# MoE expert weight streaming, hidden-feature layout and last-pair drain

A Trainium2 kernel in raw Bass, reviewed for correctness before it was run.

## The reference

~~~python
import math
import jax
import jax.numpy as jnp
from jax import lax
import numpy as np
D_MODEL = 2048
BATCH = 1
SEQ = 256
DEPTH = 1
CHUNK = 64
N_META = 16
CONV_WIDTH = D_MODEL // 2
CONV_GROUPS = 8
CONV_KERNEL = 31
HEAD_DIM = 128
N_DELTA_HEADS = (D_MODEL // 2) // HEAD_DIM
DELTA_WIDTH = N_DELTA_HEADS * HEAD_DIM
SHORT_CONV = 4
MIX_WIDTH = CONV_WIDTH + DELTA_WIDTH
N_GROUPS = 4
EXPERTS_PER_GROUP = 8
N_EXPERTS = N_GROUPS * EXPERTS_PER_GROUP
TOP_K = 2
D_EXPERT = 512
EPS = 1e-6
IN_COLS = 2 * CONV_WIDTH + 4 * DELTA_WIDTH + 2 * N_DELTA_HEADS
kernel_name = 'hybrid_conformer_deltanet_hmoe'
def rmsnorm(x, g):
    xf = x.astype(jnp.float32)
    y = xf * lax.rsqrt(jnp.mean(xf * xf, axis=-1, keepdims=True) + EPS)
    return (y * g.astype(jnp.float32)).astype(x.dtype)
def causal_depthwise_conv(x, w):
    k = w.shape[0]
    xp = jnp.pad(x, ((0, 0), (k - 1, 0), (0, 0)))
    return lax.conv_general_dilated(
        xp, w[:, None, :].astype(x.dtype), window_strides=(1,), padding='VALID',
        dimension_numbers=('NWC', 'WIO', 'NWC'), feature_group_count=x.shape[-1])
def split_in_proj(p):
    c, dl, h = CONV_WIDTH, DELTA_WIDTH, N_DELTA_HEADS
    idx = [c, 2 * c, 2 * c + 3 * dl, 2 * c + 4 * dl, 2 * c + 4 * dl + h]
    return jnp.split(p, idx, axis=-1)
def conformer_conv(glu_a, glu_b, w_dw, b_dw, ln_g, ln_b):
    y = glu_a * jax.nn.sigmoid(glu_b)
    y = causal_depthwise_conv(y, w_dw) + b_dw.astype(y.dtype)
    b_, l_, _ = y.shape
    yg = y.reshape(b_, l_, CONV_GROUPS, CONV_WIDTH // CONV_GROUPS).astype(jnp.float32)
    mu = jnp.mean(yg, axis=-1, keepdims=True)
    var = jnp.mean(jnp.square(yg - mu), axis=-1, keepdims=True)
    yg = (yg - mu) * lax.rsqrt(var + EPS)
    y = yg.reshape(b_, l_, CONV_WIDTH) * ln_g.astype(jnp.float32) + ln_b.astype(jnp.float32)
    return jax.nn.silu(y).astype(glu_a.dtype)
def chunk_gated_delta_rule(q, k, v, beta, g):
    b_, l_, h_, d_ = q.shape
    pad = (-l_) % CHUNK
    def prep(t):
        t = jnp.pad(t, ((0, 0), (pad, 0)) + ((0, 0),) * (t.ndim - 2))
        t = t.reshape((b_, -1, CHUNK) + t.shape[2:])
        return jnp.moveaxis(t, 3, 2)
    q, k, v, beta, g = prep(q), prep(k), prep(v), prep(beta), prep(g)
    gc = jnp.cumsum(g, axis=-1)
    incl = jnp.tril(jnp.ones((CHUNK, CHUNK), dtype=bool))
    strict = jnp.tril(jnp.ones((CHUNK, CHUNK), dtype=bool), -1)
    decay = jnp.exp(jnp.where(incl, gc[..., :, None] - gc[..., None, :], -jnp.inf))
    kb = k * beta[..., None]
    vb = v * beta[..., None]
    m = jnp.einsum('bnhid,bnhjd->bnhij', kb, k) * decay
    a_mat = jnp.where(strict, m, 0.0) + jnp.eye(CHUNK, dtype=jnp.float32)
    rhs = jnp.concatenate([vb, kb * jnp.exp(gc)[..., None]], axis=-1)
    sol = lax.linalg.triangular_solve(a_mat, rhs, left_side=True, lower=True, unit_diagonal=True)
    u, w = sol[..., :d_], sol[..., d_:]
    intra = jnp.einsum('bnhid,bnhjd->bnhij', q, k) * decay
    q_dec = q * jnp.exp(gc)[..., None]
    k_dec = k * jnp.exp(gc[..., -1:] - gc)[..., None]
    g_last = jnp.exp(gc[..., -1])
    xs = tuple(jnp.moveaxis(t, 1, 0) for t in (u, w, q_dec, k_dec, intra, g_last))
    def step(s, inp):
        u_c, w_c, qd_c, kd_c, intra_c, gl_c = inp
        v_new = u_c - jnp.einsum('bhcd,bhde->bhce', w_c, s)
        o_c = jnp.einsum('bhcd,bhde->bhce', qd_c, s) + jnp.einsum('bhij,bhje->bhie', intra_c, v_new)
        s = s * gl_c[..., None, None] + jnp.einsum('bhcd,bhce->bhde', kd_c, v_new)
        return s, o_c
    s0 = jnp.zeros((b_, h_, d_, d_), jnp.float32)
    _, o = lax.scan(step, s0, xs)
    o = jnp.transpose(o, (1, 0, 3, 2, 4)).reshape(b_, -1, h_, d_)
    return o[:, pad:]
def gated_deltanet(qkv, z, beta_logit, decay_logit, sc_w, a_log, dt_bias, norm_g):
    b_, l_, _ = qkv.shape
    qkv = jax.nn.silu(causal_depthwise_conv(qkv, sc_w))
    q, k, v = (t.reshape(b_, l_, N_DELTA_HEADS, HEAD_DIM).astype(jnp.float32)
               for t in jnp.split(qkv, 3, axis=-1))
    q = q * lax.rsqrt(jnp.sum(q * q, axis=-1, keepdims=True) + EPS) * (HEAD_DIM ** -0.5)
    k = k * lax.rsqrt(jnp.sum(k * k, axis=-1, keepdims=True) + EPS)
    beta = jax.nn.sigmoid(beta_logit.astype(jnp.float32))
    g = -jnp.exp(a_log.astype(jnp.float32)) * jax.nn.softplus(
        decay_logit.astype(jnp.float32) + dt_bias.astype(jnp.float32))
    o = chunk_gated_delta_rule(q, k, v, beta, g)
    o = o * lax.rsqrt(jnp.mean(o * o, axis=-1, keepdims=True) + EPS) * norm_g.astype(jnp.float32)
    o = o * jax.nn.silu(z.reshape(b_, l_, N_DELTA_HEADS, HEAD_DIM).astype(jnp.float32))
    return o.reshape(b_, l_, DELTA_WIDTH).astype(z.dtype)
def hier_moe(u, w_group, b_group, w_router, b_router, w_gate, w_up, w_down):
    b_, l_, d_ = u.shape
    t = u.reshape(-1, d_)
    glog = (t @ w_group).astype(jnp.float32) + b_group.astype(jnp.float32)
    gprob = jax.nn.softmax(glog, axis=-1)
    gsel = jnp.argmax(glog, axis=-1)
    p_group = jnp.take_along_axis(gprob, gsel[:, None], axis=-1)
    elog = ((t @ w_router).astype(jnp.float32) + b_router.astype(jnp.float32)).reshape(
        -1, N_GROUPS, EXPERTS_PER_GROUP)
    elog_sel = jnp.take_along_axis(elog, gsel[:, None, None], axis=1)[:, 0]
    top_v, top_i = lax.top_k(elog_sel, TOP_K)
    w_k = jax.nn.softmax(top_v, axis=-1) * p_group
    within = jnp.sum(jax.nn.one_hot(top_i, EXPERTS_PER_GROUP, dtype=jnp.float32) * w_k[..., None], axis=1)
    comb = jax.nn.one_hot(gsel, N_GROUPS, dtype=jnp.float32)[:, :, None] * within[:, None, :]
    comb = comb.reshape(-1, N_EXPERTS).astype(t.dtype)
    out = jnp.zeros_like(t)
    for gi in range(N_GROUPS):
        sl = slice(gi * EXPERTS_PER_GROUP, (gi + 1) * EXPERTS_PER_GROUP)
        hg = jnp.einsum('nd,edf->nef', t, w_gate[sl])
        hu = jnp.einsum('nd,edf->nef', t, w_up[sl])
        hid = jax.nn.silu(hg) * hu * comb[:, sl, None]
        out = out + jnp.einsum('nef,efd->nd', hid, w_down[sl])
    return out.reshape(b_, l_, d_)
def setup_inputs(seed: int = 0) -> dict:
    key = jax.random.key(seed)
    ks = jax.random.split(key, 24)
    f32 = jnp.float32
    def nrm(k, shape, scale):
        return jax.random.normal(k, shape, f32) * scale
    dt = jnp.exp(jax.random.uniform(ks[9], (DEPTH, N_DELTA_HEADS), f32, math.log(1e-3), math.log(1e-1)))
    return {
        'x': nrm(ks[0], (BATCH, SEQ, D_MODEL), 1.0),
        'meta': nrm(ks[1], (N_META, D_MODEL), 1.0),
        'attn_norm': 1.0 + nrm(ks[2], (DEPTH, D_MODEL), 0.02),
        'w_in': nrm(ks[3], (DEPTH, D_MODEL, IN_COLS), D_MODEL ** -0.5),
        'conv_dw_w': nrm(ks[4], (DEPTH, CONV_KERNEL, CONV_WIDTH), CONV_KERNEL ** -0.5),
        'conv_dw_b': nrm(ks[5], (DEPTH, CONV_WIDTH), 0.02),
        'conv_ln_g': 1.0 + nrm(ks[6], (DEPTH, CONV_WIDTH), 0.02),
        'conv_ln_b': nrm(ks[7], (DEPTH, CONV_WIDTH), 0.02),
        'short_conv_w': nrm(ks[8], (DEPTH, SHORT_CONV, 3 * DELTA_WIDTH), SHORT_CONV ** -0.5),
        'a_log': jnp.log(jax.random.uniform(ks[10], (DEPTH, N_DELTA_HEADS), f32, 1.0, 16.0)),
        'dt_bias': dt + jnp.log(-jnp.expm1(-dt)),
        'delta_norm_g': 1.0 + nrm(ks[11], (DEPTH, HEAD_DIM), 0.02),
        'w_out': nrm(ks[12], (DEPTH, MIX_WIDTH, D_MODEL), MIX_WIDTH ** -0.5),
        'ffn_norm': 1.0 + nrm(ks[13], (DEPTH, D_MODEL), 0.02),
        'w_group': nrm(ks[14], (DEPTH, D_MODEL, N_GROUPS), D_MODEL ** -0.5),
        'b_group': nrm(ks[15], (DEPTH, N_GROUPS), 0.01),
        'w_router': nrm(ks[16], (DEPTH, D_MODEL, N_EXPERTS), D_MODEL ** -0.5),
        'b_router': nrm(ks[17], (DEPTH, N_EXPERTS), 0.01),
        'w_gate': nrm(ks[18], (DEPTH, N_EXPERTS, D_MODEL, D_EXPERT), D_MODEL ** -0.5),
        'w_up': nrm(ks[19], (DEPTH, N_EXPERTS, D_MODEL, D_EXPERT), D_MODEL ** -0.5),
        'w_down': nrm(ks[20], (DEPTH, N_EXPERTS, D_EXPERT, D_MODEL), D_EXPERT ** -0.5),
        'final_norm': 1.0 + nrm(ks[21], (D_MODEL,), 0.02),
    }
def reference(x, meta, attn_norm, w_in, conv_dw_w, conv_dw_b, conv_ln_g, conv_ln_b,
              short_conv_w, a_log, dt_bias, delta_norm_g, w_out, ffn_norm, w_group,
              b_group, w_router, b_router, w_gate, w_up, w_down, final_norm):
    b_ = x.shape[0]
    meta_b = jnp.broadcast_to(meta[None].astype(x.dtype), (b_, N_META, D_MODEL))
    h = jnp.concatenate([meta_b, x], axis=1)
    for l in range(DEPTH):
        u = rmsnorm(h, attn_norm[l])
        glu_a, glu_b, qkv, z, beta_logit, decay_logit = split_in_proj(u @ w_in[l])
        y_conv = conformer_conv(glu_a, glu_b, conv_dw_w[l], conv_dw_b[l], conv_ln_g[l], conv_ln_b[l])
        y_delta = gated_deltanet(qkv, z, beta_logit, decay_logit, short_conv_w[l],
                                 a_log[l], dt_bias[l], delta_norm_g[l])
        h = h + jnp.concatenate([y_conv, y_delta], axis=-1) @ w_out[l]
        u = rmsnorm(h, ffn_norm[l])
        h = h + hier_moe(u, w_group[l], b_group[l], w_router[l], b_router[l],
                         w_gate[l], w_up[l], w_down[l])
    return rmsnorm(h, final_norm)[:, N_META:]
_drawn_inputs = setup_inputs
def setup_inputs(seed=0):
    import zlib
    import numpy as np
    out = dict(_drawn_inputs(seed))
    spreads = {}
    factors = {'attn_norm': 3.403,
     'conv_ln_g': 12.531,
     'conv_ln_b': 24.536,
     'delta_norm_g': 3.714,
     'ffn_norm': 2.875,
     'b_group': 177.141,
     'b_router': 5.294,
     'final_norm': 21.144,
     'conv_dw_b': 3.368}
    for name, (base, spread) in spreads.items():
        noise = np.random.default_rng([zlib.crc32(name.encode()), seed]).standard_normal(out[name].shape)
        drawn = base * np.exp(spread * noise) if base else spread * noise
        out[name] = jnp.asarray(drawn.astype(out[name].dtype))
    for name, factor in factors.items():
        out[name] = (out[name] * factor).astype(out[name].dtype)
    return out
~~~

## The kernel before

This version passed the check below.

Parts that the change does not touch are left out, as marked.

~~~python
from contextlib import ExitStack
import concourse.bass as bass
import numpy as np
from concourse import mybir
F32 = mybir.dt.float32
I32 = mybir.dt.int32
U32 = mybir.dt.uint32
ALU = mybir.AluOpType
ACT = mybir.ActivationFunctionType
AX = mybir.AxisListType.X
P = 128
D = 2048
KD = D // P
META = 16
SEQ = 256
TT = SEQ // P
T = META + SEQ
HD = 128
NH = 8
CW = 1024
TAPS = 31
SHORT = 4
QKV = 3 * NH
NG = 4
EPG = 8
NE = NG * EPG
FE = 512
KF = FE // P
CAP = 64
EPS = 1e-6
NEG = 3e38
SLOTS = 12
SLOT = 2048
BIG = 4096
BANK = 512
PAIRS = NE // 2
HISTORY = TAPS - 1 - META
C_ID, C_UP, C_LOW, C_SUP, C_ONE, C_I64, C_I32, C_FOLD = 0, 128, 256, 384, 512, 640, 704, 736
C_FOLD4 = 736 + 36
C_END = C_FOLD4 + 16
LEVELS = [1, 2, 4, 8, 16, 32, 64]
CHUNKS = [(0, META), (META, P), (META + P, P)]
GROUPS = [(c, hh) for hh in range(2) for c in range(3)]
# ... lines 44 to 80 left out
HALVES = (slice(0, CAP), slice(CAP, P))
A_BANKS, Y_BANKS, X_BANKS = (3, 7), (4, 2), (6, 5)
JOIN = len(LEVELS) - 1
PE_AT, ACT_AT, DVE_AT, POOL_AT = (delta_counts(e) for e in ("pe", "act", "dve", "pool"))
FIRST_COLUMN = {"a": 0, "b": CW, "c": 2 * CW, "z": 2 * CW + QKV * P}
BLOCKS = [("b", 0), ("a", 0)]
# ... lines 87 to 103 left out
TILES = tile_order()
LAST_C = [max(n for n, tl in enumerate(TILES) if tl[0] == "c" and tl[1] % 8 // 4 == hh) for hh in range(2)]
LAST_V = [max(n for n, tl in enumerate(TILES) if tl[0] == "c" and tl[1] // 4 == 4 + hh) for hh in range(2)]
C_ORDER = [tl[1] for tl in TILES if tl[0] == "c"]
TILES_THROUGH = [1 + max(n for n, tl in enumerate(TILES) if tl[2] == b) for b in range(len(BLOCKS))]
K_ORDER = list(range(8, 16)) + list(range(8))
FREED = [1 if s % 4 == 3 else len(BLOCKS) // 3 + 1 for s in range(SLOTS)]
SLOT_USES = len(BLOCKS) // 3 + 1
def loads_through(b):
    return sum(2 if BLOCKS[i][0] == "ba" else 1 for i in range(b % 3, b + 1, 3))
N_FIRST, N_ROWS, N_LATER = 2, 8, 10
PAUSE_AFTER = [{"turn": 1}] + [{"turn": 1, "decay": 1, "a1": 1, "apply": 1}] * 2
# ... lines 116 to 125 left out
STEP_SLOTS = step_slots()
DELTA_EVENTS = delta_events("pe", 2)
FIRST_STEP = LAST_V[0] + 2
def unused(kind, channel):
    return META - SHORT + 1 if kind == "c" and channel < NH else 0
SQUARES_AFTER = 7
WARM = 7
UT_BY_DVE, UT_BY_ACT = (0, 1, "meta", 4, 2, 6), (3, 5, 7)
def at_dve(i):
    return UT_BY_DVE.index(i)
GATHER_FIRST = (5, 6, 4, 7)
SCALED_BY_ACT, STORE_ORDER = (4, 5), (0, 1, 2, 3, 4, 6, 5, 7)
SCATTER_BANKS, LAST_SCATTER_BANKS = (2, 7, 5, 6), (2, 7, 0, 1)
DOWN_BANKS, LAST_DOWN_BANKS = (3, 4), (5, 6)
TAPS_BEFORE = 11
TAPS_BETWEEN = 2
def hybrid_kernel(nc, x, meta, attn_norm, w_in, conv_dw_w, conv_dw_b, conv_ln_g, conv_ln_b, short_conv_w,
                  a_log, dt_bias, delta_norm_g, w_out, ffn_norm, w_group, b_group, w_router, b_router,
                  w_gate, w_up, w_down, final_norm, cst_in, masks_in, out):
    with ExitStack() as ctx:
        def sb(name, cols, dt=F32):
            return ctx.enter_context(nc.sbuf_tensor(name, [P, cols], dt))
        def sem(name):
            return ctx.enter_context(nc.semaphore(name))
# ... lines 150 to 168 left out
        banks = [ctx.enter_context(nc.psum_tensor(f"bank{i}", [P, BANK], F32))[:, :] for i in range(8)]
# ... lines 170 to 266 left out
        h_loaded = sem("h_loaded")
        fin_loaded = sem("fin_loaded")
        out_stored = sem("out_stored")
        zeroed = sem("zeroed")
        rstd_ready = sem("rstd_ready")
        extra_full = [sem(f"extra_full{i}") for i in range(4)]
        gate_full = [sem(f"gate_full{i}") for i in range(2)]
        gate_done = sem("gate_done")
        up_full = sem("up_full")
        d_full = [[sem(f"d_full{x_}{i}") for i in range(2)] for x_ in range(2)]
        first_quarter = sem("first_quarter")
        up_half_done = sem("up_half_done")
        up_half_full = sem("up_half_full")
        gate2_full = sem("gate2_full")
        fin_scaled = sem("fin_scaled")
        fin_multiplied = sem("fin_multiplied")
        logit_part = sem("logit_part")
        x_normed = sem("x_normed")
        x_squared = sem("x_squared")
# ... lines 286 to 335 left out
        gather_read = sem("gather_read")
        scatter_done = sem("scatter_done")
        scatter_read = sem("scatter_read")
        selw_turned = sem("selw_turned")
        selw_ready = sem("selw_ready")
        gu_done = sem("gu_done")
        silu_gate = sem("silu_gate")
        hid_ready = sem("hid_ready")
        hid_turned = sem("hid_turned")
        hidt_ready = sem("hidt_ready")
        down_done = sem("down_done")
        down_half = sem("down_half")
        last_quarter_full = sem("last_quarter_full")
        y_act = sem("y_act")
        y_dve = sem("y_dve")
        order_dve = sem("order_dve")
        order_act = sem("order_act")
        fin_act = sem("fin_act")
        fin_dve = sem("fin_dve")
        class Order:
            def __init__(self, eng, s):
                self.eng, self.s, self.n, self.base = eng, s, 0, 0
# ... lines 358 to 370 left out
        ssq4 = small[:, 396:400]
        def column(i):
            c = (0, 2, 1, 3)[i % 4]
            return slice(BANK * c, BANK * (c + 1))
        block = ctx.enter_context(nc.Block())
        w_in_v = w_in[0].rearrange("(k p) n -> p k n", p=P)
        w_out_v = w_out[0].rearrange("(k p) n -> k p n", p=P)
        gate_v = w_gate[0].rearrange("e (p k) n -> e p (k n)", p=P)
        up_v = w_up[0].rearrange("e (p k) n -> e p (k n)", p=P)
        down_v = w_down[0].rearrange("e (g p k) n -> e g p (k n)", p=P, g=2)
        x_v = x[0].rearrange("(t p) n -> p t n", p=P)
        out_v = out[0].rearrange("(t p) n -> p t n", p=P)
        def read_rounds(eng):
            eng.wait_ge(plan_ready, 1)
            return eng.value_load(rounds_i[0:1, 0:1], min_val=1, max_val=SEQ // CAP)
        @block.sync
        def _(sp):
            sp.dma_start(x_in[:, 0, :], x_v[:, 0, :]).then_inc(x_loaded0, 16)
            sp.dma_start(x_in[:, 1, :], x_v[:, 1, :]).then_inc(x_loaded1, 16)
            w_rt3 = w_rt[:, 0:KD * 36].rearrange("p (k n) -> p k n", k=KD)
            c_ba = FIRST_COLUMN["z"] + NH * P
            later = [(w_ba[:, 0:KD * 16].rearrange("p (k n) -> p k n", k=KD),
                      w_in[0, :, c_ba:c_ba + 2 * NH].rearrange("(k p) n -> p k n", p=P)),
                     (cst[:, C_UP:], cst_in[:, C_UP:]),
# ... lines 395 to 400 left out
                     (bias36[:, NG:], b_router[0, :].partition_broadcast(P)),
                     (g_ffn_pm[:, :], ffn_norm[0].rearrange("(p k) -> p k", k=KD))]
            dw = conv_dw_w[0].rearrange("j (c n) -> (j c) n", n=P)
            for b in range(len(BLOCKS)):
# ... lines 405 to 412 left out
                for g in range(4):
# ... lines 414 to 420 left out
                    for i, kind in enumerate(kinds):
                        c0 = FIRST_COLUMN[kind] + P * first
                        sp.dma_start(slot[s].rearrange("p (k n) -> p k n", k=4)[:, :, wide * i:wide * (i + 1)],
                                     w_in_v[:, 4 * g:4 * g + 4, c0:c0 + wide]).then_inc(slot_full[s], 16)
            for n, k in enumerate(K_ORDER):
                if n >= SLOTS:
# ... lines 427 to 432 left out
                if n % 4 < 3:
                    sp.wait_ge(slot_free[n], len(BLOCKS) // 3)
                else:
                    sp.wait_ge(tile_done, TILES_THROUGH[len(BLOCKS) - 3 + n // 4])
                sp.dma_start(w_slots[n], w_out_v[k]).then_inc(slot_full[n], 16)
            sp.wait_ge(delta_dve, DVE_AT[(GROUPS[-1], "back")])
            sp.dma_start(h_res, x_v).then_inc(h_loaded, 16)
            def expert_of(view, e, ahead, *half):
                return view[(ahead + e,) + half] if isinstance(e, int) else view[(slice(ahead, NE),) + half][e]
            def load_gate(e, ahead, u, x_, again=False):
                if isinstance(u, int) and u + ahead < 2:
                    for s in (0, 1, 2, 3):
                        sp.wait_ge(slot_free[8 * x_ + s], FREED[8 * x_ + s])
                elif again:
                    sp.wait_ge(down_done, u)
                else:
                    sp.wait_ge(gate_done, u + ahead - 1)
                sp.dma_start(gate_w[x_], expert_of(gate_v, e, ahead)).then_inc(gate_full[x_], 16)
            def load_up(e, ahead, u):
                if isinstance(u, int) and u + ahead == 0:
                    for s in (4, 5, 6, 7):
                        sp.wait_ge(slot_free[s], FREED[s])
                else:
                    sp.wait_ge(gu_done, u + ahead)
                sp.dma_start(up_w, expert_of(up_v, e, ahead)).then_inc(up_full, 16)
            def load_up_in_halves(u):
                for h in range(2):
                    if h == 0:
                        sp.wait_ge(up_half_done, u)
                    else:
                        sp.wait_ge(gu_done, u)
                    part = slice(BIG * h, BIG * (h + 1))
                    sp.dma_start(up_w[:, part], up_v[u][:, part]).then_inc((up_half_full, up_full)[h], 16)
            def load_d(e, ahead, u):
                if isinstance(u, int) and u + ahead == 0:
                    sp.wait_ge(out_done, 4 * TT)
                else:
                    sp.wait_ge(down_done, u + ahead)
                for i in (1, 0):
                    sp.dma_start(down_w[i], expert_of(down_v, e, ahead, i)).then_inc(d_full[ahead][i], 16)
            def load_last_d(u):
                sp.wait_ge(gate_done, u + 1)
                sp.dma_start(gate_w[0][:, BIG:], down_v[NE - 1, 1]).then_inc(d_full[1][1], 16)
                for f, full in enumerate((d_full[1][0], last_quarter_full)):
                    part = slice(2048 * f, 2048 * (f + 1))
                    sp.dma_start(gate_w[0][:, part], down_v[NE - 1, 0][:, part]).then_inc(full, 16)
            def stream(e, u):
                load_up(e, 1, u)
                load_d(e, 0, u)
                load_gate(e, 2, u, 0)
                load_up(e, 2, u)
                load_d(e, 1, u)
                load_gate(e, 3, u, 1)
            def last_pair_of(u):
                load_up(NE - 2, 1, u)
                load_d(NE - 2, 0, u)
                load_last_d(u)
            load_gate(0, 0, 0, 0)
            load_up(0, 0, 0)
            load_gate(0, 1, 0, 1)
            load_d(0, 0, 0)
            for h in range(2):
                sp.wait_ge(first_quarter, h + 1)
                part = slice(BIG // 2 * h, BIG // 2 * (h + 1))
                sp.dma_start(gate_w[0][:, part], gate_v[2][:, part]).then_inc(gate2_full, 16)
            sp.wait_ge(gate_done, 1)
            sp.dma_start(gate_w[0][:, BIG:], gate_v[2][:, BIG:]).then_inc(gate_full[0], 16)
            load_up_in_halves(1)
            load_gate(0, 3, 0, 1)
            load_up_in_halves(2)
            load_d(0, 1, 0)
            load_up_in_halves(3)
            load_d(2, 0, 2)
            load_gate(2, 2, 2, 0)
            load_up_in_halves(4)
            load_d(2, 1, 2)
            load_gate(2, 3, 2, 1)
            with sp.Fori(4, NE - 3, 2) as e:
                stream(e, e)
            last_pair_of(NE - 2)
            rounds = read_rounds(sp)
            with sp.If(rounds > 1):
                with sp.Fori(1, rounds) as r:
                    load_gate(0, 0, r * NE, 0, True)
                    load_up(0, 0, r * NE)
                    load_gate(0, 1, r * NE, 1)
                    with sp.Fori(0, NE - 3, 2) as e:
                        stream(e, r * NE + e)
                    last_pair_of(r * NE + NE - 2)
            sp.wait_ge(gate_done, rounds * NE)
            sp.dma_start(fin_b, final_norm.partition_broadcast(P)).then_inc(fin_loaded, 16)
            for n, i in enumerate(STORE_ORDER):
                if i in SCALED_BY_ACT:
                    sp.wait_ge(fin_scaled, SCALED_BY_ACT.index(i) + 1)
                else:
                    sp.wait_ge(fin_dve, [j for j in STORE_ORDER if j not in SCALED_BY_ACT].index(i) + 1)
                sp.dma_start(out_v[:, i // 4, column(i)], un[:, i // 4, column(i)]).then_inc(out_stored, 16)
            sp.wait_ge(out_stored, 16 * 4 * TT)
        @block.tensor
        def _(pe):
# ... lines 533 to 716 left out
            def project_out(t, chunks, quarters=range(4)):
                for n_k in chunks:
                    if n_k < SLOTS:
                        pe.wait_ge(slot_full[n_k], 16 * (loads_through(len(BLOCKS) - 3 + n_k // 4) + 1))
                    else:
                        pe.wait_ge(extra_full[n_k - SLOTS], 16)
# ... lines 723 to 725 left out
                    for q in quarters:
                        last = mm(banks[4 * t + q], mixT[:, k, P * t:P * (t + 1)], w_slots[n_k][:, BANK * q:BANK * (q + 1)],
                                  start=n_k == 0, stop=n_k == KD - 1)
                        if n_k == KD - 1:
                            last.then_inc(out_done, 1)
                    if t == 1 and n_k < SLOTS:
                        last.then_inc(slot_free[n_k], 1)
# ... lines 733 to 764 left out
            for q, tile_read in enumerate((tile_read0, tile_read1)):
                pe.wait_ge(tile_read, len(TILES) // 2)
                for _ in project_out(0, range(4), (q,)):
                    pass
# ... lines 769 to 839 left out
            def turn_weights(p):
                if not isinstance(p, int) or p > 0:
                    pe.wait_ge(scatter_read, 8 * p)
                else:
                    pe.wait_ge(selw_first, 1)
# ... lines 845 to 847 left out
            def gate_up(p, x_, after_first=None, after_second=None):
                u = 2 * p + x_
                for quarter in range(4):
                    is_up, second = quarter // 2, quarter % 2
                    if quarter == 0 and (not isinstance(u, int) or u > 0):
                        pe.wait_ge(silu_gate, u)
                    if quarter == 2 and (not isinstance(u, int) or u > 0):
                        pe.wait_ge(hid_ready, u)
                    up_in_halves = isinstance(u, int) and 1 <= u <= 4
                    if isinstance(u, int) and u == 2 and quarter == 0:
                        pe.wait_ge(gate2_full, 32)
                    elif quarter == (1 if isinstance(u, int) and u == 2 else 0):
                        pe.wait_ge(gate_full[x_], 16 * (p + 1))
                    if quarter == 2 and up_in_halves:
                        pe.wait_ge(up_half_full, 16 * u)
                    if quarter == (3 if up_in_halves else 2):
                        pe.wait_ge(up_full, 16 * (u + 1))
                    w = up_w if is_up else gate_w[x_]
                    for k in range(8 * second, 8 * second + 8):
                        if x_ == 0 and not is_up and k % 4 == 0:
                            pe.wait_ge(gather_read, 4 * p + k // 4 + 1)
                        for i in range(2):
                            c0 = FE * k + FE // 2 * i
                            last = mm(banks[is_up][CAP * i:CAP * (i + 1), 0:FE // 2], uTe[:, k, CAP * x_:CAP * (x_ + 1)],
                                      w[:, c0:c0 + FE // 2], start=k == 0, stop=k == KD - 1)
                        if isinstance(u, int) and u == 0 and quarter == 0 and k % 4 == 3:
                            last.then_inc(first_quarter, 1)
                    if quarter == 1:
                        last.then_inc(gate_done, 1)
                    if isinstance(u, int) and u < 4 and quarter == 2:
                        last.then_inc(up_half_done, 1)
                    if quarter == 3:
                        last.then_inc(gu_done, 1)
                    if quarter == 0 and after_first:
                        after_first()
                    if quarter == 1 and after_second:
                        after_second()
            def turn_hidden(u):
                for j in range(KF // 2):
                    last = tr(banks[2][:, P * j:P * (j + 1)], hid_f[:, j, :], ident)
                last.then_inc(hid_turned, 1)
            def down_part(w, x_, n_f, f, q, to=DOWN_BANKS):
                for v in range(2):
                    c0 = 2048 * (f % 2) + 1024 * v + BANK * q
                    last = mm(banks[to[q]][CAP * v:CAP * (v + 1), :], hidT[:, x_, 2 * (f % 2) + f // 2, :],
                              w[f // 2][:, c0:c0 + BANK], start=n_f == 0, stop=n_f == KF - 1)
                return last
            def down(p, x_, turned_between=None):
                u = 2 * p + x_
                pe.wait_ge(hidt_ready, u + 1)
                if not isinstance(u, int) or u > 0:
                    pe.wait_ge(y_act, u)
                    pe.wait_ge(y_dve, u)
                pe.wait_ge(d_full[x_][1], 16 * (p + 1))
                for n_f, f in enumerate((2, 3)):
                    for q in range(2):
                        if turned_between is not None and n_f == q == 1:
                            pe.wait_ge(hid_ready, turned_between + 1)
                        down_part(down_w, x_, n_f, f, q)
                if turned_between is not None:
                    turn_hidden(turned_between)
                pe.wait_ge(d_full[x_][0], 16 * (p + 1))
                for q in range(2):
                    for n_f, f in ((2, 0), (3, 1)):
                        last = down_part(down_w, x_, n_f, f, q)
                    last.then_inc((down_half, down_done)[q], 1)
            def last_down(p, r):
                u = 2 * p + 1
                pe.wait_ge(hidt_ready, u + 1)
                pe.wait_ge(d_full[1][1], 16 * (p + 1))
                for n_f, f in enumerate((2, 3)):
                    for q in range(2):
                        down_part(last_down_w, 1, n_f, f, q, LAST_DOWN_BANKS)
                pe.wait_ge(d_full[1][0], 16 * (p + 1))
                for q in range(2):
                    for n_f, f in ((2, 0), (3, 1)):
                        if q == 0 and f == 1:
                            pe.wait_ge(last_quarter_full, 16 * (r + 1))
                        last = down_part(last_down_w, 1, n_f, f, q, LAST_DOWN_BANKS)
                    last.then_inc((down_half, down_done)[q], 1)
            def scatter(p, sb=SCATTER_BANKS):
                pe.wait_ge(selw_ready, p + 1)
                pe.wait_ge(y_dve, 2 * p + 2)
                for i in range(8):
                    if i == 2:
                        pe.wait_ge(y_act, 2 * p + 2)
                    if i >= len(sb):
                        pe.wait_ge(scatter_read, 8 * p + i - len(sb) + 1)
                    mm(banks[sb[i % len(sb)]], sel_wT[:, P * (i // 4):P * (i // 4 + 1)],
                       ypair[:, column(i)], start=True, stop=True).then_inc(scatter_done, 1)
            def turns(p):
                if not isinstance(p, int) or p > 0:
                    pe.wait_ge(scatter_read, 8 * p)
                pe.wait_ge(hid_ready, 2 * p + 1)
                turn_weights(p)
                turn_hidden(2 * p)
            def pair(p, first_pair, last_pair, r=None):
                def between():
                    turns(p)
                    if first_pair:
                        if isinstance(p, int):
                            pe.wait_ge(plan_ready, 1)
                        down(p, 0)
                if not first_pair:
                    scatter(p - 1)
                gate_up(p, 1, None, between)
                if not first_pair:
                    down(p, 0, 2 * p + 1 if last_pair else None)
                if last_pair:
                    last_down(p, r)
                else:
                    gather(p + 1)
                    gate_up(p + 1, 0, lambda: pe.wait_ge(hid_ready, 2 * p + 2), lambda: turn_hidden(2 * p + 1))
                    down(p, 1)
            def one_round(r):
                if not isinstance(r, int):
                    gather(r * PAIRS)
                gate_up(r * PAIRS, 0)
                pair(r * PAIRS, True, False)
                if isinstance(r, int):
                    pair(1, False, False)
                with pe.Fori(2 if isinstance(r, int) else 1, PAIRS - 1) as i:
                    pair(r * PAIRS + i, False, False)
                pair(r * PAIRS + PAIRS - 1, False, True, r)
                scatter(r * PAIRS + PAIRS - 1, LAST_SCATTER_BANKS)
            one_round(0)
            rounds = read_rounds(pe)
            with pe.If(rounds > 1):
                with pe.Fori(1, rounds) as r:
                    one_round(r)
        @block.scalar
        def _(act):
            act_fn = nc.scalar.activation
            own = Order(act, order_act)
# ... lines 982 to 1004 left out
            for t, loaded in enumerate((x_loaded0, x_loaded1)):
# ... lines 1006 to 1012 left out
                act.wait_ge(rstd_ready, 2 + t)
                act_fn(x_in[:, t, D // 2:], x_in[:, t, D // 2:], ACT.Copy, scale=rstd[:, t + 1:t + 2]).then_inc(x_half_normed, 1)
            act.wait_ge(cols_ready, 1)
            for i in UT_BY_ACT:
# ... lines 1017 to 1022 left out
            def take_raw(n, i):
# ... lines 1024 to 1026 left out
                skip = unused("c", C_ORDER[i])
                act_fn(raw[:, C_ORDER[i], SHORT - 1 + skip:], banks[n % 2][:, 0:T - skip], ACT.Copy).then_inc(
                    (tile_read0, tile_read1)[n % 2], 1)
            def silu_raw(i):
# ... lines 1031 to 1050 left out
            def delta():
                for g in GROUPS:
# ... lines 1053 to 1090 left out
                    act.wait_ge(delta_pe, PE_AT[(g, "solve")])
                    act_fn(w_tok[0:m], bk[7][0:m], ACT.Copy).then_inc(delta_act, 1)
                    yield
                    if c:
# ... lines 1095 to 1147 left out
            for t in range(TT):
# ... lines 1149 to 1163 left out
                act.wait_ge(logit_part, 4 * (t + 1))
                act_fn(lgT[:, P * t:P * (t + 1)], banks[2][:, P * t:P * (t + 1)], ACT.Copy).then_inc(logits_copied, 1)
                for g in range(4):
                    normalise(g)
# ... lines 1168 to 1172 left out
            def silu(u):
                act.wait_ge(gate_done, u + 1)
                if not isinstance(u, int) or u > 0:
                    act.wait_ge(hid_ready, u)
                act_fn(hs, banks[0][:, 0:FE // 2], ACT.Silu).then_inc(silu_gate, 1)
            def take_hidden(u, x_):
                act.wait_ge(hid_turned, u + 1)
                act_fn(hidT[:, x_], banks[2][:, 0:KF * CAP].rearrange("p (k n) -> p k n", k=KF), ACT.Copy
                       ).then_inc(hidt_ready, 1)
            def take_weights(p):
                act.wait_ge(selw_turned, p + 1)
                act_fn(sel_wT, banks[7][:, 0:SEQ], ACT.Copy).then_inc(selw_ready, 1)
            def take_y(u, x_, bank=DOWN_BANKS[1]):
                act.wait_ge(down_done, u + 1)
                for v in range(2):
                    c0 = 1024 * v + BANK
                    last = act_fn(ypair[CAP * x_:CAP * (x_ + 1), c0:c0 + BANK], banks[bank][CAP * v:CAP * (v + 1), :], ACT.Copy)
                last.then_inc(y_act, 1)
            def pair(p, last_pair):
                take_hidden(2 * p, 0)
                take_weights(p)
                silu(2 * p + 1)
                if last_pair:
                    take_hidden(2 * p + 1, 1)
                    take_y(2 * p, 0)
                    take_y(2 * p + 1, 1, LAST_DOWN_BANKS[1])
                else:
                    take_y(2 * p, 0)
                    take_hidden(2 * p + 1, 1)
                    silu(2 * p + 2)
                    take_y(2 * p + 1, 1)
            def one_round(r):
                silu(r * NE)
                with act.Fori(0, PAIRS - 1) as i:
                    pair(r * PAIRS + i, False)
                pair(r * PAIRS + PAIRS - 1, True)
            use_table("silu_and_others")
            act.wait_ge(plan_ready, 1)
            silu(0)
            pair(0, False)
            with act.Fori(1, PAIRS - 1) as i:
                pair(i, False)
            pair(PAIRS - 1, True)
            rounds = read_rounds(act)
            with act.If(rounds > 1):
                with act.Fori(1, rounds) as r:
                    one_round(r)
            ln_exp_table()
            first_added = act.value_load(rounds_i[0:1, 1:2], min_val=8 * PAIRS - 7, max_val=8 * PAIRS * (SEQ // CAP) - 7)
            for t in range(TT):
                for q in range(4):
                    act.wait_ge(scatter_read, first_added + 4 * t + q)
                    v = column(q)
                    own.then(act_fn(junk2[:, v], h_res[:, t, v], ACT.Square, accum_out=ssp[:, q:q + 1]))
# ... lines 1227 to 1233 left out
            for n, i in enumerate(SCALED_BY_ACT):
                act.wait_ge(fin_multiplied, n + 1)
                v = column(i)
                act_fn(un[:, 1, v], un[:, 1, v], ACT.Copy, scale=rsh[:, 1:2]).then_inc(fin_scaled, 1)
        @block.vector
        def _(dve):
# ... lines 1240 to 1250 left out
            def normalise_half(t):
                dve.wait_ge(rstd_ready, 2 + t)
                v = x_in[:, t, 0:D // 2]
                ts(v, v, rstd[:, t + 1:t + 2], None, ALU.mult).then_inc(x_normed, 1)
            def take_x(i):
                t, g = i // 4, i % 4
# ... lines 1257 to 1260 left out
            dve.wait_ge(rstd_ready, 1)
            ts(m_in, m_in, rstd[0:META, 0:1], None, ALU.mult).then_inc(m_normed, 1)
            normalise_half(0)
            dve.wait_ge(cols_turned, 1)
# ... lines 1265 to 1271 left out
            tt(uT[:, :, 0:META], banks[1][:, 0:KD * META].rearrange("p (k n) -> p k n", n=META),
               g_attn.unsqueeze(2).to_broadcast([P, KD, META]), ALU.mult).then_inc(ut_dve, 1)
            for i in (4, 2, 6):
                take_x(i)
# ... lines 1276 to 1281 left out
            def gates():
# ... lines 1283 to 1290 left out
                stt(out=ta[:, :, :], in0=tb[:, :, :], scalar=-1.0, in1=tb[:, :, :], op0=ALU.mult, op1=ALU.max)
                ts(gdec[:, :, :], tb[:, :, :], 0.0, None, ALU.max).then_inc(gate_dve, 1)
                dve.wait_ge(gate_act, 4)
                tt(gdec[:, :, :], gdec[:, :, :], ta[:, :, :], ALU.add).then_inc(gate_dve, 1)
                dve.wait_ge(gate_dve, 3)
                stt(out=gdec[:, :, :], in0=gdec[:, :, :], scalar=-1.0, in1=ea.unsqueeze(1).to_broadcast([P, 3, NH]),
                    op0=ALU.mult, op1=ALU.mult).then_inc(gate_dve, 1)
                ts(beta[:, :, :], beta[:, :, :], 1.0, None, ALU.add).then_inc(gate_dve, 1)
                dve.wait_ge(gate_dve, 5)
                dve.reciprocal(beta[:, :, :], beta[:, :, :]).then_inc(gate_dve, 1)
# ... lines 1301 to 1506 left out
            def exponents(t):
                ts(ngm[:, t:t + 1], gm8[:, t, 0:1], -1.0, None, ALU.mult).then_inc(route_first, 1)
                tt(dv[:, t:t + 1], ev[:, t, 1:2], ev[:, t, 0:1], ALU.subtract).then_inc(route_second, 1)
            def weights(t):
# ... lines 1511 to 1535 left out
            def add_out(t, q):
                dve.wait_ge(out_done, 4 * t + q + 1)
                v = h_res[:, t, BANK * q:BANK * (q + 1)]
                tt(v, v, banks[4 * t + q][:, :], ALU.add).then_inc(h_ready, 1)
# ... lines 1540 to 1570 left out
            def plan():
                dve.wait_ge(totals_done, 1)
                step(dve.tensor_reduce(cmx, ranks[:, 2 * NE:], AX, ALU.max))
                for i in range(1, SEQ // CAP):
                    own.then(ts(rnd[:, i - 1:i], cmx, float(i * CAP), None, ALU.is_gt))
                own.settle()
                step(dve.tensor_reduce(cmx, rnd, AX, ALU.add))
                step(ts(cmx, cmx, 1.0, None, ALU.add))
                own.then(dve.tensor_copy(rounds_i[:, 0:1], cmx))
                step(ts(rnd[:, 0:1], cmx, float(8 * PAIRS), -7.0, ALU.mult, ALU.add))
                dve.tensor_copy(rounds_i[:, 1:2], rnd[:, 0:1]).then_inc(plan_ready, 1)
            def select(e):
# ... lines 1583 to 1586 left out
            def take_gathered(p):
                for g in range(4):
                    dve.wait_ge(gather_done, 4 * p + g + 1)
                    tt(uTe[:, 4 * g:4 * g + 4, :], bk[GATHER_FIRST[g] if isinstance(p, int) and p == 0 else 5 + g % 2], b4(g_ffn_pm[:, 4 * g:4 * g + 4]), ALU.mult
                       ).then_inc(gather_read, 1)
            def gated_hidden(u):
                dve.wait_ge(silu_gate, u + 1)
                if not isinstance(u, int) or u > 0:
                    dve.wait_ge(hid_turned, u)
                dve.wait_ge(gu_done, u + 1)
                tt(hid, hs, banks[1][:, 0:FE // 2], ALU.mult).then_inc(hid_ready, 1)
            def take_y(u, x_, bank=DOWN_BANKS[0]):
                dve.wait_ge(down_half, u + 1)
                for v in range(2):
                    c0 = 1024 * v
                    last = dve.tensor_copy(ypair[CAP * x_:CAP * (x_ + 1), c0:c0 + BANK], banks[bank][CAP * v:CAP * (v + 1), :])
                last.then_inc(y_dve, 1)
            def add_block(i, sb):
                v = h_res[:, i // 4, column(i)]
                tt(v, v, banks[sb[i % len(sb)]][:, :], ALU.add).then_inc(scatter_read, 1)
            def add_scattered(p, sb=SCATTER_BANKS):
                for i in range(8):
                    dve.wait_ge(scatter_done, 8 * p + i + 1)
                    add_block(i, sb)
            def pair(p, e, first_pair, last_pair):
                if not first_pair:
                    add_scattered(p - 1)
                if not last_pair:
                    dve.wait_ge(selw_turned, p + 1)
                    select(e + 2)
                gated_hidden(2 * p + 1)
                take_y(2 * p, 0)
                if not last_pair:
                    take_gathered(p + 1)
                    gated_hidden(2 * p + 2)
                take_y(2 * p + 1, 1, (LAST_DOWN_BANKS if last_pair else DOWN_BANKS)[0])
            def one_round(r):
                if not isinstance(r, int):
                    add_scattered(r * PAIRS - 1, LAST_SCATTER_BANKS)
                    dve.wait_ge(selw_turned, r * PAIRS)
                    nxt = ts(rank3[:, :, 0:NE], rank3[:, :, 0:NE], -float(CAP), None, ALU.add)
                    nxt.then_inc(next_ranks, 1)
                    dve.wait_ge(next_ranks, r)
                    select(0)
                take_gathered(r * PAIRS)
                if isinstance(r, int):
                    plan()
                gated_hidden(r * NE)
                pair(r * PAIRS, 0, True, False)
                with dve.Fori(1, PAIRS - 1) as i:
                    pair(r * PAIRS + i, 2 * i, False, False)
                pair(r * PAIRS + PAIRS - 1, NE - 2, False, True)
            one_round(0)
            rounds = read_rounds(dve)
# ... lines 1641 to 1649 left out
            for i in range(8):
                dve.wait_ge(scatter_done, first_added + i)
                add_block(i, LAST_SCATTER_BANKS)
                if i == 5:
# ... lines 1654 to 1662 left out
        def _(pool):
            pool.memset(region_h[:, 0:P + BANK], 0.0).then_inc(warm_zeroed, 1)
            pool.memset(glu[:, :, 0:HISTORY], 0.0).then_inc(zeroed, 1)
            pool.memset(ba_tok[:, :, :], 0.0).then_inc(zeroed, 1)
            pool.memset(w_rt[:, KD * 36:], 0.0).then_inc(zeroed, 1)
            pool.memset(w_ba[:, KD * 16:], 0.0).then_inc(zeroed, 1)
            pool.wait_ge(x_turned, 2 * 4 + 1)
            pool.memset(raw[:, :, 0:SHORT - 1], 0.0).then_inc(zeroed, 1)
# ... lines 1671 to 1706 left out
            for i in SCALED_BY_ACT:
                pool.wait_ge(scatter_read, first_added + i)
                v = column(i)
                pool.tensor_tensor(un[:, 1, v], h_res[:, 1, v], fin_b[:, v], ALU.mult).then_inc(fin_multiplied, 1)
_INS = ["x", "meta", "attn_norm", "w_in", "conv_dw_w", "conv_dw_b", "conv_ln_g", "conv_ln_b", "short_conv_w",
        "a_log", "dt_bias", "delta_norm_g", "w_out", "ffn_norm", "w_group", "b_group", "w_router", "b_router",
        "w_gate", "w_up", "w_down", "final_norm"]
def kernel(**inputs):
# ... lines 1715 to 1722 left out
    for name, a in named:
        arrays[f"in_{name}_dram"] = a
        args.append(nc.dram_tensor(f"in_{name}_dram", a.shape, _mybir.dt.from_np(a.dtype), kind="ExternalInput").ap())
    args.append(nc.dram_tensor("out_0_dram", (1, SEQ, D), F32, kind="ExternalOutput").ap())
# ... lines 1727 to 1730 left out
~~~

## The change

The change relabels the 512 hidden features so that each partition holds four consecutive rows of `w_down`. A whole expert's down weight then arrives as one DMA with long contiguous rows, and the gate/up matmuls read their columns through a matching strided view. The weight stream is reordered to request gate weights earlier. The last pair drains faster: its down weights arrive in separately signalled pieces, ACT and DVE share the evacuation of each output bank, and the last scatter starts each column block as soon as that block is copied.

~~~diff
--- before.py
+++ after.py
@@ -272,9 +272,10 @@
         extra_full = [sem(f"extra_full{i}") for i in range(4)]
         gate_full = [sem(f"gate_full{i}") for i in range(2)]
         gate_done = sem("gate_done")
         up_full = sem("up_full")
-        d_full = [[sem(f"d_full{x_}{i}") for i in range(2)] for x_ in range(2)]
+        last_even_full = sem("last_even_full")
+        d_full = [sem(f"d_full{x_}") for x_ in range(2)]
         first_quarter = sem("first_quarter")
         up_half_done = sem("up_half_done")
         up_half_full = sem("up_half_full")
         gate2_full = sem("gate2_full")
@@ -344,9 +345,11 @@
         hid_turned = sem("hid_turned")
         hidt_ready = sem("hidt_ready")
         down_done = sem("down_done")
         down_half = sem("down_half")
-        last_quarter_full = sem("last_quarter_full")
+        last_y_dve = sem("last_y_dve")
+        last_y_act = sem("last_y_act")
+        last_quarter_full = [sem(f"last_quarter_full{i}") for i in range(2)]
         y_act = sem("y_act")
         y_dve = sem("y_dve")
         order_dve = sem("order_dve")
         order_act = sem("order_act")
@@ -376,9 +379,10 @@
         w_in_v = w_in[0].rearrange("(k p) n -> p k n", p=P)
         w_out_v = w_out[0].rearrange("(k p) n -> k p n", p=P)
         gate_v = w_gate[0].rearrange("e (p k) n -> e p (k n)", p=P)
         up_v = w_up[0].rearrange("e (p k) n -> e p (k n)", p=P)
-        down_v = w_down[0].rearrange("e (g p k) n -> e g p (k n)", p=P, g=2)
+        down_v = w_down[0].rearrange("e (p g k) n -> e g p (k n)", p=P, g=2)
+        down_all = w_down[0].rearrange("e (p k) n -> e p (k n)", p=P)
         x_v = x[0].rearrange("(t p) n -> p t n", p=P)
         out_v = out[0].rearrange("(t p) n -> p t n", p=P)
         def read_rounds(eng):
             eng.wait_ge(plan_ready, 1)
@@ -463,30 +467,30 @@
                         sp.wait_ge(gu_done, u)
                     part = slice(BIG * h, BIG * (h + 1))
                     sp.dma_start(up_w[:, part], up_v[u][:, part]).then_inc((up_half_full, up_full)[h], 16)
             def load_d(e, ahead, u):
-                if isinstance(u, int) and u + ahead == 0:
-                    sp.wait_ge(out_done, 4 * TT)
-                else:
+                sp.wait_ge(out_done, 4 * TT)
+                if not isinstance(u, int) or u + ahead > 0:
                     sp.wait_ge(down_done, u + ahead)
-                for i in (1, 0):
-                    sp.dma_start(down_w[i], expert_of(down_v, e, ahead, i)).then_inc(d_full[ahead][i], 16)
+                sp.dma_start(region_qy[:, 0:2 * BIG], expert_of(down_all, e, ahead)).then_inc(d_full[ahead], 16)
             def load_last_d(u):
                 sp.wait_ge(gate_done, u + 1)
-                sp.dma_start(gate_w[0][:, BIG:], down_v[NE - 1, 1]).then_inc(d_full[1][1], 16)
-                for f, full in enumerate((d_full[1][0], last_quarter_full)):
+                sp.dma_start(gate_w[0][:, BIG:], down_v[NE - 1, 1]).then_inc(d_full[1], 16)
+                for f, full in enumerate(last_quarter_full):
                     part = slice(2048 * f, 2048 * (f + 1))
                     sp.dma_start(gate_w[0][:, part], down_v[NE - 1, 0][:, part]).then_inc(full, 16)
             def stream(e, u):
+                load_gate(e, 2, u, 0)
                 load_up(e, 1, u)
                 load_d(e, 0, u)
-                load_gate(e, 2, u, 0)
+                load_gate(e, 3, u, 1)
                 load_up(e, 2, u)
                 load_d(e, 1, u)
-                load_gate(e, 3, u, 1)
             def last_pair_of(u):
                 load_up(NE - 2, 1, u)
-                load_d(NE - 2, 0, u)
+                sp.wait_ge(down_done, u)
+                for i, full in ((1, d_full[0]), (0, last_even_full)):
+                    sp.dma_start(down_w[i], down_v[NE - 2, i]).then_inc(full, 16)
                 load_last_d(u)
             load_gate(0, 0, 0, 0)
             load_up(0, 0, 0)
             load_gate(0, 1, 0, 1)
@@ -498,16 +502,16 @@
             sp.wait_ge(gate_done, 1)
             sp.dma_start(gate_w[0][:, BIG:], gate_v[2][:, BIG:]).then_inc(gate_full[0], 16)
             load_up_in_halves(1)
             load_gate(0, 3, 0, 1)
+            load_d(0, 1, 0)
             load_up_in_halves(2)
-            load_d(0, 1, 0)
+            load_gate(2, 2, 2, 0)
             load_up_in_halves(3)
             load_d(2, 0, 2)
-            load_gate(2, 2, 2, 0)
+            load_gate(2, 3, 2, 1)
             load_up_in_halves(4)
             load_d(2, 1, 2)
-            load_gate(2, 3, 2, 1)
             with sp.Fori(4, NE - 3, 2) as e:
                 stream(e, e)
             last_pair_of(NE - 2)
             rounds = read_rounds(sp)
@@ -866,11 +870,11 @@
                     for k in range(8 * second, 8 * second + 8):
                         if x_ == 0 and not is_up and k % 4 == 0:
                             pe.wait_ge(gather_read, 4 * p + k // 4 + 1)
                         for i in range(2):
-                            c0 = FE * k + FE // 2 * i
+                            quads = w[:, FE * k:FE * (k + 1)].rearrange("p (q i j) -> p i q j", i=2, j=2)
                             last = mm(banks[is_up][CAP * i:CAP * (i + 1), 0:FE // 2], uTe[:, k, CAP * x_:CAP * (x_ + 1)],
-                                      w[:, c0:c0 + FE // 2], start=k == 0, stop=k == KD - 1)
+                                      quads[:, i], start=k == 0, stop=k == KD - 1)
                         if isinstance(u, int) and u == 0 and quarter == 0 and k % 4 == 3:
                             last.then_inc(first_quarter, 1)
                     if quarter == 1:
                         last.then_inc(gate_done, 1)
@@ -891,41 +895,54 @@
                     c0 = 2048 * (f % 2) + 1024 * v + BANK * q
                     last = mm(banks[to[q]][CAP * v:CAP * (v + 1), :], hidT[:, x_, 2 * (f % 2) + f // 2, :],
                               w[f // 2][:, c0:c0 + BANK], start=n_f == 0, stop=n_f == KF - 1)
                 return last
-            def down(p, x_, turned_between=None):
+            def down(p, x_, turned_between=None, r=None):
                 u = 2 * p + x_
                 pe.wait_ge(hidt_ready, u + 1)
                 if not isinstance(u, int) or u > 0:
                     pe.wait_ge(y_act, u)
                     pe.wait_ge(y_dve, u)
-                pe.wait_ge(d_full[x_][1], 16 * (p + 1))
+                pe.wait_ge(d_full[x_], 16 * (p + 1))
                 for n_f, f in enumerate((2, 3)):
                     for q in range(2):
                         if turned_between is not None and n_f == q == 1:
                             pe.wait_ge(hid_ready, turned_between + 1)
                         down_part(down_w, x_, n_f, f, q)
                 if turned_between is not None:
                     turn_hidden(turned_between)
-                pe.wait_ge(d_full[x_][0], 16 * (p + 1))
+                    pe.wait_ge(last_even_full, 16 * (r + 1))
                 for q in range(2):
                     for n_f, f in ((2, 0), (3, 1)):
                         last = down_part(down_w, x_, n_f, f, q)
                     last.then_inc((down_half, down_done)[q], 1)
             def last_down(p, r):
                 u = 2 * p + 1
                 pe.wait_ge(hidt_ready, u + 1)
-                pe.wait_ge(d_full[1][1], 16 * (p + 1))
+                pe.wait_ge(d_full[1], 16 * (p + 1))
                 for n_f, f in enumerate((2, 3)):
                     for q in range(2):
                         down_part(last_down_w, 1, n_f, f, q, LAST_DOWN_BANKS)
-                pe.wait_ge(d_full[1][0], 16 * (p + 1))
+                pe.wait_ge(last_quarter_full[0], 16 * (r + 1))
                 for q in range(2):
-                    for n_f, f in ((2, 0), (3, 1)):
-                        if q == 0 and f == 1:
-                            pe.wait_ge(last_quarter_full, 16 * (r + 1))
-                        last = down_part(last_down_w, 1, n_f, f, q, LAST_DOWN_BANKS)
-                    last.then_inc((down_half, down_done)[q], 1)
+                    down_part(last_down_w, 1, 2, 0, q, LAST_DOWN_BANKS)
+                pe.wait_ge(last_quarter_full[1], 16 * (r + 1))
+                for q in range(2):
+                    down_part(last_down_w, 1, 3, 1, q, LAST_DOWN_BANKS).then_inc((down_half, down_done)[q], 1)
+            def last_scatter(p, r):
+                pe.wait_ge(selw_ready, p + 1)
+                pe.wait_ge(y_dve, 2 * p + 2)
+                for i in range(8):
+                    if i == 1:
+                        pe.wait_ge(y_act, 2 * p + 2)
+                    if i == 2:
+                        pe.wait_ge(last_y_dve, r + 1)
+                    if i == 3:
+                        pe.wait_ge(last_y_act, r + 1)
+                    if i >= len(LAST_SCATTER_BANKS):
+                        pe.wait_ge(scatter_read, 8 * p + i - len(LAST_SCATTER_BANKS) + 1)
+                    mm(banks[LAST_SCATTER_BANKS[i % len(LAST_SCATTER_BANKS)]], sel_wT[:, P * (i // 4):P * (i // 4 + 1)],
+                       ypair[:, column(i)], start=True, stop=True).then_inc(scatter_done, 1)
             def scatter(p, sb=SCATTER_BANKS):
                 pe.wait_ge(selw_ready, p + 1)
                 pe.wait_ge(y_dve, 2 * p + 2)
                 for i in range(8):
@@ -951,9 +968,9 @@
                 if not first_pair:
                     scatter(p - 1)
                 gate_up(p, 1, None, between)
                 if not first_pair:
-                    down(p, 0, 2 * p + 1 if last_pair else None)
+                    down(p, 0, 2 * p + 1 if last_pair else None, r)
                 if last_pair:
                     last_down(p, r)
                 else:
                     gather(p + 1)
@@ -968,9 +985,9 @@
                     pair(1, False, False)
                 with pe.Fori(2 if isinstance(r, int) else 1, PAIRS - 1) as i:
                     pair(r * PAIRS + i, False, False)
                 pair(r * PAIRS + PAIRS - 1, False, True, r)
-                scatter(r * PAIRS + PAIRS - 1, LAST_SCATTER_BANKS)
+                last_scatter(r * PAIRS + PAIRS - 1, r)
             one_round(0)
             rounds = read_rounds(pe)
             with pe.If(rounds > 1):
                 with pe.Fori(1, rounds) as r:
@@ -1181,22 +1198,27 @@
                        ).then_inc(hidt_ready, 1)
             def take_weights(p):
                 act.wait_ge(selw_turned, p + 1)
                 act_fn(sel_wT, banks[7][:, 0:SEQ], ACT.Copy).then_inc(selw_ready, 1)
-            def take_y(u, x_, bank=DOWN_BANKS[1]):
+            def take_y(u, x_):
                 act.wait_ge(down_done, u + 1)
                 for v in range(2):
                     c0 = 1024 * v + BANK
-                    last = act_fn(ypair[CAP * x_:CAP * (x_ + 1), c0:c0 + BANK], banks[bank][CAP * v:CAP * (v + 1), :], ACT.Copy)
+                    last = act_fn(ypair[CAP * x_:CAP * (x_ + 1), c0:c0 + BANK], banks[DOWN_BANKS[1]][CAP * v:CAP * (v + 1), :], ACT.Copy)
                 last.then_inc(y_act, 1)
+            def last_take_y(u):
+                for q, done, ready in ((0, down_half, y_act), (1, down_done, last_y_act)):
+                    act.wait_ge(done, u + 1)
+                    c0 = 1024 + BANK * q
+                    act_fn(ypair[CAP:P, c0:c0 + BANK], banks[LAST_DOWN_BANKS[q]][CAP:P, :], ACT.Copy).then_inc(ready, 1)
             def pair(p, last_pair):
                 take_hidden(2 * p, 0)
                 take_weights(p)
                 silu(2 * p + 1)
                 if last_pair:
                     take_hidden(2 * p + 1, 1)
                     take_y(2 * p, 0)
-                    take_y(2 * p + 1, 1, LAST_DOWN_BANKS[1])
+                    last_take_y(2 * p + 1)
                 else:
                     take_y(2 * p, 0)
                     take_hidden(2 * p + 1, 1)
                     silu(2 * p + 2)
@@ -1594,14 +1616,18 @@
                 if not isinstance(u, int) or u > 0:
                     dve.wait_ge(hid_turned, u)
                 dve.wait_ge(gu_done, u + 1)
                 tt(hid, hs, banks[1][:, 0:FE // 2], ALU.mult).then_inc(hid_ready, 1)
-            def take_y(u, x_, bank=DOWN_BANKS[0]):
+            def take_y(u, x_):
                 dve.wait_ge(down_half, u + 1)
                 for v in range(2):
                     c0 = 1024 * v
-                    last = dve.tensor_copy(ypair[CAP * x_:CAP * (x_ + 1), c0:c0 + BANK], banks[bank][CAP * v:CAP * (v + 1), :])
+                    last = dve.tensor_copy(ypair[CAP * x_:CAP * (x_ + 1), c0:c0 + BANK], banks[DOWN_BANKS[0]][CAP * v:CAP * (v + 1), :])
                 last.then_inc(y_dve, 1)
+            def last_take_y(u):
+                for q, done, ready in ((0, down_half, y_dve), (1, down_done, last_y_dve)):
+                    dve.wait_ge(done, u + 1)
+                    dve.tensor_copy(ypair[CAP:P, BANK * q:BANK * (q + 1)], banks[LAST_DOWN_BANKS[q]][0:CAP, :]).then_inc(ready, 1)
             def add_block(i, sb):
                 v = h_res[:, i // 4, column(i)]
                 tt(v, v, banks[sb[i % len(sb)]][:, :], ALU.add).then_inc(scatter_read, 1)
             def add_scattered(p, sb=SCATTER_BANKS):
@@ -1618,9 +1644,12 @@
                 take_y(2 * p, 0)
                 if not last_pair:
                     take_gathered(p + 1)
                     gated_hidden(2 * p + 2)
-                take_y(2 * p + 1, 1, (LAST_DOWN_BANKS if last_pair else DOWN_BANKS)[0])
+                if last_pair:
+                    last_take_y(2 * p + 1)
+                else:
+                    take_y(2 * p + 1, 1)
             def one_round(r):
                 if not isinstance(r, int):
                     add_scattered(r * PAIRS - 1, LAST_SCATTER_BANKS)
                     dve.wait_ge(selw_turned, r * PAIRS)
~~~

## The check

The check is the build for the chip, then a run in the instruction-level simulator with its race detector on. The run must end, and the outputs must be finite and agree with the reference within bounds. The ways it can end:

A. it passes
B. a data race: two accesses to the same memory (SBUF, PSUM or DRAM) that nothing orders, a PSUM bank conflict among them
C. a semaphore race: a wait that different increments can meet, or an increment or clear that is not ordered with a wait and can change what the wait sees
D. deadlock or hang: instructions wait on each other for ever, whether the build finds the cycle, the simulator stops, or the run times out
E. NaN or inf turns up in an output or on the way
F. wrong values: finite, but they differ from the reference by more than the check allows
G. a read of memory that was never written or still holds another tile's data, or an access out of bounds
H. the build refuses the kernel: no space, an operand or instruction that the hardware rules do not allow, or a check of the builder such as low-precision accumulation
I. the chip stops the program with an error

## The review, before the run

**Feature layout.** The new `quads` view maps hidden half `i`, column `(q, j)`, to feature `4q + 2i + j`. `down_all` maps partition `p`, block `k`, to row `4p + k`. `down_v` gives `4p + 2g + k`. `down_part` uses `w[f // 2]` and column block `f % 2` with `hidT` index `2*(f%2) + f//2`. That is g = i and k = j, so the three agree. Gate and up use the same view, so their product stays aligned. Only the summation order changes.

The single load needs `down_w[0]` and `down_w[1]` to be the two BIG halves of `region_qy[:, 0:2 * BIG]`. That definition is hidden but very likely.

**Moving operand.** `quads[:, i]` is [128, 128, 2] against a two-dimensional output of 256 columns. Sizes match and dim 0 is still the partition. Only a strict shape comparison in the builder would object.

**`d_full`.** In round 0 each semaphore gets two straight-line loads (pairs 0 and 1), 13 loop loads (e = 4..28) and one from the last pair. That is 16, matching `16 * (p + 1)`. Later rounds give 15 + 1. A load into `region_qy` waits `down_done >= u + ahead`, so the earlier expert has finished reading both halves and no two increments of one semaphore overlap.

**Last even expert.** `down_w[1]` signals `d_full[0]` and is read first (f = 2, 3). `down_w[0]` signals `last_even_full`, waited at `16 * (r + 1)` before f = 0, 1. Safe.

**Last odd expert.** The upper half signals `d_full[1]`; the quarters signal `last_quarter_full[0]` and `[1]`, read as f = 0 and f = 1. `gate_w[0]` is free because `load_last_d` waits `gate_done >= 31`.

**Stream order and deadlock.** PE runs gu(u), down(u-1), gu(u+1), down(u). The new stream waits gate_done u+1, gu_done u+1, down_done u, gate_done u+2, gu_done u+2, down_done u+1. Each is reached with weights already requested. In the prologue, d1 needs down(0), which sits inside gu(1) after its gate half and does not need up 2. Gate 4 waits gate_done 3 and gate 5 waits 4. Later rounds follow the same order. No cycle. The repeated `out_done` wait is already satisfied after the first load.

**Last scatter.** Blocks 0..3 are columns 0, 1024, 512 and 1536.
- Block 0: both experts from DVE, `y_dve` 2p+2.
- Block 1: odd half from ACT, `y_act` 2p+2; even half from DVE earlier.
- Block 2: odd half from DVE, `last_y_dve`; even half from ACT, covered by the `y_act` wait.
- Block 3: odd half from ACT, `last_y_act`; even half likewise covered.

`y_act` and `y_dve` still rise once per expert. Banks 2, 7, 0, 1 are free through `hidt_ready`, `selw_ready` and `hid_ready`. Reuse of banks 5 and 6 in a later round follows all four y waits in PE order.

**PSUM sharing, least trusted.** After `down_half`, DVE reads `banks[5][0:CAP]` while ACT may read `banks[5][CAP:P]`. Bank 6 repeats this after `down_done`. Nothing orders the two engines. CAP is 64, so they touch quadrants 0-1 and 2-3. The Trainium skill's PSUM page says collisions are per bank and 32-partition quadrant, and that different quadrants of one bank ran clean. Only a detector working on whole banks would object. PE meanwhile writes bank 6 while bank 5 is read, and it has finished both banks before `down_done`.

**SBUF on the drain.** DVE writes `ypair[CAP:P, 0:1024]` and ACT writes columns 1024:2048. These are disjoint, and PE reads only finished columns. The partition shift 0:64 to 64:128 existed before.

Two more semaphores net is a small cost.

A 0.74, B 0.11, C 0.02, D 0.02, E 0.01, F 0.03, G 0.01, H 0.05, I 0.01

Forecast: A

## The result

The version passed the check. It also gave the right result on a Trainium2 chip.

## Why

**Feature order.** Three places had to move together. The view `rearrange("p (q i j) -> p i q j", i=2, j=2)` puts feature 4q + 2i + j in row half `i`, column 2q + j, of the hidden tile, for gate and up alike. `down_all` puts row 4p + k in partition `p`, block `k`, and the new `down_v` puts row 4p + 2g + k there.

`turn_hidden` and the index `2 * (f % 2) + f // 2` are unchanged. In the passing version they paired row half g and column 2p + k with row 256g + 2p + k. The same half and column now carry feature 4p + 2g + k, which is the row that the new views load. Changing `down_v` alone, or the view for only one of gate and up, would have mixed features and given finite wrong values (not run).

**One load per expert.** `load_d` writes `region_qy[:, 0:2 * BIG]` after `sp.wait_ge(down_done, u + ahead)`. That increment sits on the last down matmul of the earlier expert, so both halves have been read. In round 0 each `d_full` semaphore gets 2 + 13 + 1 = 16 completions, in a later round 15 + 1. Both fit `16 * (p + 1)`.

The last even expert still loads in two pieces. Its second piece signals `last_even_full`, waited at `16 * (r + 1)`. Had both pieces raised `d_full[0]`, partial increments of the two could together have met the wait before the first piece landed (not run).

**Request order.** In `stream` every wait names work whose weights were requested earlier. Gate u+2 follows `gate_done` u+1, and up u+1 follows `gu_done` u+1. In the prologue `load_d(0, 1, 0)` now precedes `load_up_in_halves(2)`. It waits for `down_done` 1, and the first pair runs `down(p, 0)` inside `between`, after the gate half of expert 1. Nothing there needs expert 2's up weights.

**Shared banks in the drain.** After one `down_half` or `down_done`, DVE reads `banks[LAST_DOWN_BANKS[q]][0:CAP, :]` and ACT reads `[CAP:P, :]`, with no order between them. CAP is 64, so DVE has partitions 0-63 and ACT 64-127, which are different 32-partition quadrants. The Trainium skill's PSUM page reports that two engines on different quadrants of one bank run clean, while the same quadrant collides even when both only read. A split by columns would have put both engines in every quadrant.

**Last scatter.** `column` visits columns 0, 1024, 512 and 1536. The odd expert's pieces come from DVE first copy, ACT first copy, DVE second and ACT second. The waits before blocks 0 to 3 are `y_dve`, `y_act`, `last_y_dve` and `last_y_act`, in that order. The even expert's columns are covered because the count 2p + 2 on `y_dve` and `y_act` includes the increments that follow that expert's copies. Taking blocks in plain column order under the same waits could have read columns 512:1024 before their copy (not run).

For the odd expert of the last pair, `y_act` and `y_dve` now both stand for bank 5 alone. That is enough, since PE passes all four waits inside `last_scatter` before anything in a later round reuses banks 5 and 6.

**Not settled.** The printed result does not say whether `rounds > 1` was taken. The later-round counts rest on reading alone. The definitions of `down_w`, `last_down_w` and `hid_f` are in lines left out. No run times the new order or the view with runs of two elements.

## On a chip

A simulator pass alone leaves open whether ACT and DVE may really read one PSUM bank together in different quadrants; the Trainium skill's PSUM page reports such pairs clean, and this version gave the right result on a Trainium2 chip. Whether that run entered a second round, and whether the drain is faster there, rests on nothing shown.

## The review in hindsight

The forecast was right. The deciding step was "CAP is 64, so they touch quadrants 0-1 and 2-3": it found the place in the change where two engines touch one PSUM bank with nothing to order them, and closed it with the partition numbers and the measured rule. The block-by-block list for the last scatter closed the other open place, by matching the order of `column` to the four semaphores.

One step is thinner than it reads. "That is g = i and k = j, so the three agree" takes for granted how a column of the hidden tile reaches `hidT`, which goes through `hid_f`. The support was at hand: the earlier version passed with the same turning code and rows 256g + 2p + k, so half g and column 2p + k were already known to meet block k of part g. The review also did not say that the later-round path may never run in the check.

## What to carry to other kernels

When a weight layout changes, write the feature number as a formula at the producer, at the turning step and at the consumer, and use the earlier passing version to fix the steps that are out of sight. When two engines share the emptying of one PSUM bank with no order between them, check that they split it by 32-partition quadrants and not by columns. When one load or copy is broken into pieces whose increments nothing orders, give each piece that is waited for separately its own semaphore, and match the consumer's visiting order to the order in which the pieces finish.
